# A change to a kernel

A Trainium2 kernel in raw Bass. Each change is traced through the code before it is run; then its result is given, and at the end why.

## The inputs

From the reference program:

~~~python
D_MODEL = 1024
BATCH = 1
SEQ = 256
DEPTH = 1
D_MIX = D_MODEL
ATT_HEADS = 8
ATT_KV_HEADS = 2
ATT_HEAD_DIM = D_MIX // 16
ATT_WIDTH = ATT_HEADS * ATT_HEAD_DIM
ATT_KV_WIDTH = ATT_KV_HEADS * ATT_HEAD_DIM
WINDOW = 128
MLSTM_HEADS = 4
MLSTM_WIDTH = D_MIX - ATT_WIDTH
MLSTM_HEAD_DIM = MLSTM_WIDTH // MLSTM_HEADS
MLSTM_CHUNK = 64
QK_CONV_WIDTH = 4
IN_COLS = ATT_WIDTH + 2 * ATT_KV_WIDTH + 4 * MLSTM_WIDTH + 2 * MLSTM_HEADS
X_HEADS = 4
X_HEAD_DIM = D_MODEL // X_HEADS
MEM_LEN = 256
D_FF = 2816
FFN_CONV_WIDTH = 3
RMS_EPS = 1e-6
NEG_BIG = -1e30
DEPTH_2 = 2
CHUNK = 64
N_A = max(1, DEPTH_2 // 2)
N_B = DEPTH_2 - N_A
GDN_HEADS = 8
GDN_HEAD_DIM = 128
GDN_WIDTH = GDN_HEADS * GDN_HEAD_DIM
CONV_WIDTH = 4
SB_HEADS = 16
SB_HEAD_DIM = 64
SB_WIDTH = SB_HEADS * SB_HEAD_DIM
Q_BLOCK = 128
EPS = 1e-6
_drawn_inputs = setup_inputs
def setup_inputs(seed=0):
    out = dict(first_inputs(seed))
    for name, value in second_inputs(seed + 1).items():
        if name != "x":
            out[name + "_2"] = value
    return out
def setup_inputs(seed=0):
    import zlib
    import numpy as np
    out = dict(_drawn_inputs(seed))
    spreads = {}
    factors = {'norm_mix_g': 6.434,
     'conv_qk_b': 8.0,
     'attn_sinks': 4.001,
     'norm_xattn_g': 8.0,
     'norm_mem_g': 8.0,
     'norm_ffn_g': 3.789,
     'conv_ffn_b': 5.439,
     'norm_final_g': 2.83,
     'norm_g_2': 8.0,
     'b_ada_2': 2.899,
     'a_log_a_2': 3.215,
     'o_gain_a_2': 8.0,
     'kv_norm_g_2': 8.0,
     'b_ada_kv_2': 8.0,
     'k_gain_2': 8.0,
     'q_gain_b_2': 8.0}
    for name, (base, spread) in spreads.items():
        noise = np.random.default_rng([zlib.crc32(name.encode()), seed]).standard_normal(out[name].shape)
        drawn = base * np.exp(spread * noise) if base else spread * noise
        out[name] = jnp.asarray(drawn.astype(out[name].dtype))
    for name, factor in factors.items():
        out[name] = (out[name] * factor).astype(out[name].dtype)
    return out
~~~

## The kernel

This version passes the check below. Parts that the changes do not touch are left out, as marked.

~~~python
from contextlib import ExitStack
import numpy as np
import concourse.bass as bass
from concourse import mybir
F32 = mybir.dt.float32
F32R = mybir.dt.float32r
ALU = mybir.AluOpType
ACT = mybir.ActivationFunctionType
AX = mybir.AxisListType.X
P = 128
T = 256
KC = 8
D = 1024
DFF = 2816
FC = DFF // P
EPS = 1e-6
BIG = 1e30
NRAW = 5
NHL = 3
NTR = 6
NPROJ = 3
PIECES = 4
LAG = 1
GROUPS = [(0, 1), (1, 2), (2, 4), (4, 6), (6, 8)]
LNEXP = "natural_log_exp_and_others"
VEC = {}
CON = {}
def _place(table, names):
    at = 0
    for name, n in names:
        table[name] = (at, n)
        at += n
    return at
NVEC = _place(VEC, [
# ... lines 35 to 38 left out
NCON = _place(CON, [
# ... lines 40 to 42 left out
CONR = {}
NCONR = _place(CONR, [("ident", 128), ("strict", 128), ("incl", 128)])
# ... lines 45 to 48 left out
    def put(name, a):
        at, n = CON[name]
        c[:a.shape[0], at:at + a.shape[1]] = a
# ... lines 52 to 73 left out
def query_columns():
    return np.concatenate([np.r_[j * 64:j * 64 + 64, (j + 4) * 64:(j + 4) * 64 + 64] for j in range(4)])
def unit_layout(w, kc, width):
    rows, cols = w.shape
    if kc == 8:
        a = w.reshape(8, P, cols // width, width)
        return a.transpose(2, 1, 0, 3).reshape(-1, P * kc * width)
    a = w.reshape(2, kc, P, cols // width, width)
    return a.transpose(3, 0, 2, 1, 4).reshape(-1, P * kc * width)
def unit_order():
    u = []
    def add(name, first, n=1, kc=8, w=256):
        for i in range(first, first + n):
            u.append((name, i, kc, w))
    ada = [("ada0", i) for i in range(12)] + [("adakv", i) for i in range(8)] + [("ada1", i) for i in range(12)]
    def mixed(name, first, n, every):
        for i in range(first, first + n):
            add(name, i)
            if every and i % every == every - 1:
                add(*ada.pop(0))
# ... lines 94 to 108 left out
        for part in range(3):
# ... lines 110 to 115 left out
    mixed("sbv", 0, 4, 1)
    assert not ada
    add("sbq", 0, 4)
    add("sbz", 0, 4)
    add("outb", 0, 4)
    return u
def is_ada(unit):
    return unit[0].startswith("ada")
COUNTED = {
    "hi": "hi", "lo": "lo", "unit": "unit", "ada": "ada", "adamm": "adamm", "adaadd": "adaadd",
    "sq": "sq", "sqadd": "sqadd", "ones": "ones", "rs": "rs",
    "xg": "norm_dve", "xm": "norm_dve", "xs": "norm_dve", "glo": "norm_dve", "fin": "norm_dve",
    "xa": "norm_act", "ghi": "norm_act",
    "aq": "proj_act", "ak": "proj_act", "cid": "proj_act", "csilu": "proj_act", "mo": "proj_act",
    "xk": "proj_act", "xq": "proj_act", "upid": "proj_act", "upsilu": "proj_act", "uphi": "proj_act",
    "gid": "proj_act", "gsilu": "proj_act", "za": "proj_act", "sbz": "proj_act", "szs": "proj_act",
    "av": "proj_dve", "ctap": "proj_dve", "mv": "proj_dve", "xv": "proj_dve", "res": "proj_dve",
    "uprs": "proj_dve", "uptap1": "proj_dve", "uptap2": "proj_dve", "upz": "proj_dve", "uplo": "proj_dve",
    "gtap": "proj_dve", "sbv": "proj_dve", "dacc": "proj_dve", "dsq": "proj_act",
# ... lines 135 to 158 left out
class Plan:
    def __init__(self):
        self.units = unit_order()
        self.jobs = []
        self.load = self.prep = self.unit = self.part = self.slots = self.piece = 0
        self.limit = 0
        self.loaded_free = set()
        self.slot_free = [True] * NHL
        self.lows, self.deferred, self.carried, self.late = [], [], [], []
# ... lines 168 to 173 left out
    def add(self, kind, *i):
        self.jobs.append((kind, *i))
        self.done.add((kind, *i))
    def at(self, name, i=0):
        return next(k for k, u in enumerate(self.units) if u[0] == name and u[1] == i)
    def load_units(self):
        while self.load < len(self.units) and (self.load < NRAW or self.load - NRAW in self.loaded_free):
            self.load += 1
    def pop_low(self):
        k, q = self.lows.pop(0)
        self.add("lo", k, q)
        if q == PIECES - 1:
            self.loaded_free.add(k)
            self.load_units()
    def flush_lows(self):
        while self.lows:
            self.pop_low()
    def can_prep(self, k):
        p = self.prep
        return p < len(self.units) and (p <= k or (p <= k + NRAW - 2 and self.real[p] - self.real[k] < NHL)) and (
            self.piece > 0 or is_ada(self.units[p]) or self.slot_free[self.slots % NHL])
# ... lines 195 to 209 left out
        self.add("hi", k, self.piece)
        self.lows.append((k, self.piece))
        if len(self.lows) > LAG:
            self.pop_low()
        self.piece += 1
        if self.piece == PIECES:
            self.piece = 0
            self.prep += 1
    def ada_part(self):
        k, part = self.carried[0]
        name, i = self.units[k][:2]
        if part == 3 and any(o[1] != name or o[2] % 2 == i % 2 for o in self.late):
            self.run_late(True)
        self.add("ada", k, part)
        self.carried[0][1] += 1
        if part == 3:
            self.carried.pop(0)
            self.loaded_free.add(k)
            self.load_units()
            self.late.append([6, name, i])
    def run_late(self, all_=False):
        for item in list(self.late):
            item[0] -= 1
            if item[0] > 0 and not all_:
                continue
            self.late.remove(item)
            self.add("adamm", item[1], item[2])
            self.add("adaadd", item[1], item[2])
    def step(self):
        k = self.unit
        name, i, kc, w = self.units[k]
        if is_ada(self.units[k]):
            self.carried.append([k, 0])
            self.prep = max(self.prep, k + 1)
            self.unit += 1
            return self.step() if self.unit < self.limit else None
        self.run_late()
        if self.part == 0:
            while self.prep <= k:
                self.prep_unit()
        while self.prep < len(self.units) and is_ada(self.units[self.prep]):
            self.prep += 1
        if self.can_prep(k):
            self.prep_unit()
        if self.deferred:
            self.deferred.pop(0)()
        if self.carried:
            self.ada_part()
        while self.lows and self.lows[0][0] <= k:
            self.pop_low()
        self.add("part", k, self.part)
        self.part += 1
        if self.part == 4:
            self.part = 0
            self.unit += 1
            self.slot_free[self.slot_of[k]] = True
            self.add("unit", k)
            if kc == 8 or i % 2:
                self.done.add((name + "!", i))
                self.handler[name](i)
    def run_to(self, k):
        self.limit = k
        while self.unit < k:
            self.step()
        while self.deferred:
            self.deferred.pop(0)()
    def blend(self, gens, width, limit, rate=1):
        self.limit = limit
        gens, active, parked = list(gens), [], []
        while gens or active or parked:
# ... lines 280 to 291 left out
            for _ in range(rate):
                if self.unit < limit:
                    self.step()
                    if self.unit == limit:
                        self.flush_lows()
    def stat(self, site, i):
        self.add("sq", site, i)
        self.add("sqadd", site, i)
    def rstd(self, site):
        self.flush_lows()
        self.add("ones", site)
        self.add("rs", site)
    def split_group(self, site, i):
        self.add("ghi", site, i)
        self.add("glo", site, i)
    def gain_steps(self, site):
        for i in range(len(GROUPS) + 1):
            if i < len(GROUPS):
                self.add("xg", site, i)
            if i:
                self.split_group(site, i - 1)
                yield
    def mod_steps(self, site):
        self.add("xm", site, 0)
        for i in range(len(GROUPS)):
            if i + 1 < len(GROUPS):
                self.add("xm", site, i + 1)
            self.add("xa", site, i)
            self.split_group(site, i)
            yield
    def make(self):
        add = self.add
# ... lines 324 to 334 left out
        def on_mqk(i):
            add("cid", i)
            def rest():
                add("ctap", i)
                if i == 3:
                    self.deferred.extend([lambda n=n: add("csilu", n) for n in range(4)])
            later(rest)
        def on_akv(i):
            add("ak")
            add("av")
# ... lines 345 to 361 left out
        def mem_norm():
            for i in range(4):
                self.stat("mem", i)
                yield
            yield
            self.rstd("mem")
            yield
            yield from self.gain_steps("mem")
# ... lines 370 to 411 left out
        def residual(name, site):
            def f(i):
                add("res", name, i)
                self.stat(site, i)
            return f
# ... lines 417 to 448 left out
        def on_xo(i):
            add("res", "xo", i)
            add("xs", i)
            if i < 3:
                self.stat("ffn", i)
# ... lines 454 to 458 left out
        def on_up(c):
            add("uprs", c)
            add("upid", c)
            def rest():
                add("upz", c)
                add("uphi", c)
                add("uplo", c)
            self.deferred.extend([lambda: add("uptap1", c), lambda: add("uptap2", c), lambda: add("upsilu", c), rest])
        def on_down(i):
            c = i // 2
            add("res", "down", c)
            add("dsq", c)
            add("dacc", c)
# ... lines 472 to 485 left out
        def on_qkva(u):
            add("gid", u)
            def rest():
                add("gtap", u)
                if u >= 8:
                    add("gsilu", u - 8)
            later(rest)
# ... lines 493 to 588 left out
        def norm_q():
            for _ in range(8):
                yield
            add("f_m", "b")
            yield from self.mod_steps("b")
        tail = []
        def head_norm(name):
            def f(i):
                def g():
                    add("h_sq", name, i)
                    yield
                    add("h_ones", name, i)
                    add("h_rs", name, i)
                    add("h_n", name, i)
                tail.append(g())
            return f
        def tails():
            while ("sbq!", 3) not in self.done or tail:
                for g in list(tail):
                    if next(g, "end") == "end":
                        tail.remove(g)
                yield
        def on_sbz(i):
            add("sbz", i)
            if i == 2:
                for n in range(3):
                    add("szs", n)
# ... lines 616 to 645 left out
class Own:
    def __init__(self, sem):
        self.sem = sem
        self.n = 0
    def mark(self, ins):
        ins.then_inc(self.sem, 1)
        self.n += 1
    @property
    def last(self):
        return self.sem, self.n
class Once:
    def __init__(self, e):
        self.e = e
        self.seen = {}
    def wait_ge(self, sem, n):
        if self.seen.get(sem.name, 0) < n:
            self.e.wait_ge(sem, n)
            self.seen[sem.name] = n
def program(nc, xT, memT, vec, con, conr, wg1, wg2, wst, wsd, outT):
    plan = Plan().make()
    units, jobs = plan.units, plan.jobs
# ... lines 667 to 672 left out
    SLOPES = [2.0 ** (-(h + 1)) for h in range(8)]
    ctx = ExitStack()
    with ctx:
        def sb(name, shape, dt=F32, c=ctx):
            return c.enter_context(nc.sbuf_tensor(name, shape, dt))
        def sem(name):
            return ctx.enter_context(nc.semaphore(name))
        S = {n: sem("s_" + n) for n in sorted(set(COUNTED.values()))}
        s_raw = [sem(f"s_raw{i}") for i in range(NRAW)]
        s_in = {n: sem("s_in_" + n) for n in ("x0", "x1", "x2", "x3", "mem", "vec", "con", "con2", "conr", "g")}
        s_out = sem("s_out")
        own_act, own_dve, own_pool = sem("s_own_act"), sem("s_own_dve"), sem("s_own_pool")
        def on(*job):
            return S[COUNTED[job[0]]], rank[job]
        def tick(kind):
            return S[COUNTED[kind]], 1
        def landed(name):
            return s_in[name], 32 if name == "g" else 16
        def arrived(k):
            return s_raw[k % NRAW], 16 * (k // NRAW + 1)
        def at(name, i=0):
            return plan.at(name, i)
        def unit_done(name, i):
            return on("unit", at(name, i))
        ps = [ctx.enter_context(nc.psum_tensor(f"ps{i}", [P, 512], F32))[:, :] for i in range(8)]
        raw = [sb(f"raw{i}", [P, 2048]) for i in range(NRAW)]
        whi = [sb(f"whi{i}", [P, 2048], F32R) for i in range(NHL)]
        wlo = [sb(f"wlo{i}", [P, 2048], F32R) for i in range(NHL)]
        cst = sb("cst", [P, NCON])
        crt = sb("crt", [P, NCONR], F32R)
        vc = sb("vc", [P, NVEC])
        x = sb("x", [P, KC, T])
        tmp = sb("tmp", [P, KC, T])
        p0hi = sb("p0hi", [P, KC, T], F32R)
        p0lo = sb("p0lo", [P, KC, T], F32R)
        g1 = sb("g1", [P, KC, 8])
        g2 = sb("g2", [P, KC, 16])
        cact = sb("cact", [P, 8])
        mod = sb("mod", [P, 64])
        R0, R1, R2 = (sb(f"rows{i}", [8, 512]) for i in range(3))
        cols = sb("cols", [P, 64])
        sm = sb("sm", [P, 72])
        tr = [sb(f"tr{i}", [P, 512])[:, :] for i in range(NTR)]
        rs = sb("rs", [P, T])
        acc = sb("acc", [P, T])
        aacc = sb("aacc", [P, 2, T])
        ph = ExitStack()
        m_x = sb("m_x", [P, KC, T], c=ph)
        p1hi = sb("p1hi", [P, KC, T], F32R, ph)
        p1lo = sb("p1lo", [P, KC, T], F32R, ph)
        xk = sb("xk", [P, KC, T], c=ph)
        pa = ExitStack()
        aqT = sb("aqT", [P, 4, T], c=pa)
        akT = sb("akT", [P, T], c=pa)
        av = sb("av", [P, 2, P], c=pa)
# ... lines 728 to 757 left out
        def V(name, i=0, n=1, p=P):
            a = VEC[name][0]
            return vc[0:p, a + i:a + i + n]
        def C(name, a=0, b=None, p=P):
            a0, n = CON[name]
            return cst[0:p, a0 + a:a0 + (n if b is None else b)]
        def CR(name):
            a0, n = CONR[name]
            return crt[:, a0:a0 + n]
        ident, ones = C("ident"), C("ones")
        def flat(a):
            return a.rearrange("p a b -> p (a b)")
        def rep(a, n):
            return a.unsqueeze(1).broadcast_to([a.shape[0], n, a.shape[1]])
# ... lines 772 to 776 left out
        IN = {"aq": (p0hi, p0lo, "mix"), "akv": (p0hi, p0lo, "mix"), "mqk": (p0hi, p0lo, "mix"),
# ... lines 778 to 783 left out
        NORM = {"mix": (x, "g_mix", p0hi, p0lo), "mem": (m_x, "g_mem", p1hi, p1lo), "x": (x, "g_x", p0hi, p0lo),
                "ffn": (x, "g_ffn", p0hi, p0lo), "a": (x, None, p0hi, p0lo), "kv": (x, None, q1hi, q1lo),
                "b": (x, None, p0hi, p0lo)}
        MOD = {"a": (8, 0), "kv": (56, 48), "b": (32, 24)}
        def group_of(c):
            return next(i for i, (a, b) in enumerate(GROUPS) if a <= c < b)
        def ready(name, c):
            site = IN[name][2]
            if site:
                return on("glo", site, group_of(c))
            return {"wout": lambda: on("w_lo", c) if c < 4 else on("m_lo", c - 4), "xo": lambda: on("c_lo", c // 2),
                    "down": lambda: on("uplo", c), "outa": lambda: on("d_olo", c // 2),
                    "outb": lambda: on("k_lo", c)}[name]()
        FREES = {"aq": "aq", "akv": "av", "mqk": "ctap", "mv": "mv", "mo": "mo", "xk": "xk", "xv": "xv", "xq": "xq",
                 "up": "uprs", "qkva": "gtap", "za": "za", "sbv": "sbv", "sbz": "sbz", "outb": "resb"}
        def frees(name, i):
            if name == "akv":
                return on("av")
            if name in ("wout", "xo", "down", "outa"):
                return on("res", name, i // 2 if name == "down" else i)
            if name in ("sbk", "sbq"):
                return on("h_n", name[2], i)
            return on(FREES[name], i)
        groups = [u[:2] for u in units if not is_ada(u) and (u[2] == 8 or u[1] % 2)]
        turn = {g: n for n, g in enumerate(groups)}
        def bank_of(name, i):
            return ps[turn[name, i] % NPROJ]
        def sq_tile(site, i):
            if site == "mem":
                return flat(xk[:, 2 * i:2 * i + 2, :])
            return tr[4 + i % 2]
        stats = ps[7]
        order_ = {}
# ... lines 817 to 820 left out
        def _(e):
            def load(name, dst, src):
                e.dma_start(dst, src).then_inc(s_in[name], 16)
            na = nb = 0
            load("vec", vc[:, :], vec)
            for i in range(4):
                load(f"x{i}", x[:, 2 * i:2 * i + 2, :], xT[:, 2 * i:2 * i + 2, :])
            load("con", cst[:, 0:NCON0], con[:, 0:NCON0])
            for k, (name, i, kc, w) in enumerate(units):
                if k == 3:
                    load("conr", crf, conr)
                    load("con2", cst[:, NCON0:], con[:, NCON0:])
                    load("g", g1[:, :, :], wg1)
                    load("g", g2[:, :, :], wg2)
                if k == 5:
                    load("mem", m_x[:, :, :], memT)
                if kc == 8:
                    src = wst[na]
                    na += 1
                else:
                    src = wsd[nb]
                    nb += 1
                if k >= NRAW:
                    if is_ada(units[k - NRAW]):
                        e.wait_ge(*on("ada", k - NRAW, 3))
                    else:
                        e.wait_ge(*on("lo", k - NRAW, 3))
                e.dma_start(raw[k % NRAW][:, 0:kc * w], src).then_inc(s_raw[k % NRAW], 16)
            for i in range(4):
                e.wait_ge(*on("resb", i))
                e.dma_start(outT[:, 2 * i:2 * i + 2, :], x[:, 2 * i:2 * i + 2, :]).then_inc(s_out, 16)
            e.wait_ge(s_out, 64)
        @block.gpsimd
        def _(pool):
            e, own = Once(pool), Own(own_pool)
            for kind, *i in jobs:
                if kind == "ada":
                    k, part = i
                    a = aacc[:, units[k][1] % 2, :]
                    r = raw[k % NRAW][:, :].rearrange("p (k w) -> p k w", k=KC)
                    two = r[:, 2 * part:2 * part + 2, :]
                    c2 = cact[:, 2 * part:2 * part + 2].unsqueeze(2).broadcast_to([P, 2, T])
                    if part == 0:
                        e.wait_ge(*arrived(k))
                        e.wait_ge(*on("csilu", "c"))
                        pool.tensor_tensor(two, two, c2, ALU.mult).then_inc(*tick("ada"))
                        continue
                    own.mark(pool.tensor_tensor(two, two, c2, ALU.mult))
                    e.wait_ge(*own.last)
                    e.wait_ge(*on("ada", k, part - 1))
                    ins = pool.tensor_tensor(r[:, 0:2, :], r[:, 0:2, :], two, ALU.add)
                    if part == 3:
                        own.mark(ins)
                        e.wait_ge(*own.last)
                        name, n = units[k][:2]
                        before = [j for j in jobs[:order_["ada", k, 3]] if j[0] == "adamm" and j[2] % 2 == n % 2]
                        if before:
                            e.wait_ge(*on(*before[-1]))
                        ins = pool.tensor_tensor(a, r[:, 0, :], r[:, 1, :], ALU.add)
                    ins.then_inc(*tick("ada"))
        @block.scalar
        def _(act):
            e, own = Once(act), Own(own_act)
            table = {"lnexp": False}
            def lnexp():
                if not table["lnexp"]:
                    act.preload_act_table_set(LNEXP)
                    table["lnexp"] = True
            def silu(out, in_, f=ACT.Silu):
                table["lnexp"] = False
                return act.activation(out, in_, f)
            e.wait_ge(*landed("vec"))
            silu(cact[:, :], V("c", 0, 8)).then_inc(*tick("csilu"))
            for kind, *i in jobs:
                if kind == "hi":
                    k, q = i
                    kc, w = units[k][2:]
                    per = -(-kc // PIECES)
                    a, b = q * per * w, min(kc, (q + 1) * per) * w
                    n = real[k] - 1
                    e.wait_ge(*arrived(k))
                    if n >= NHL:
                        e.wait_ge(S["unit"], n - NHL + 1)
                    act.activation(whi[n % NHL][:, a:b], raw[k % NRAW][:, a:b], ACT.Copy).then_inc(*tick("hi"))
                elif kind == "sq":
                    site, n = i
                    if site == "mix":
                        e.wait_ge(*landed(f"x{n}"))
                    elif site == "mem":
                        e.wait_ge(*landed("mem"))
                    elif site == "ffn" and n == 3:
                        e.wait_ge(*on("xs", n))
                    else:
                        e.wait_ge(*on("res", {"x": "wout", "ffn": "xo", "kv": "outa"}[site], n))
# ... lines 915 to 918 left out
                elif kind == "rs":
                    site, = i
                    e.wait_ge(*on("ones", site))
                    e.wait_ge(*landed("con"))
                    if site == "x":
# ... lines 924 to 934 left out
                elif kind == "ghi":
# ... lines 936 to 944 left out
                    if site in ("x", "ffn", "a", "b"):
                        e.wait_ge(*unit_done(*{"x": ("wout", 3), "ffn": ("xo", 3), "a": ("down", 15), "b": ("outa", 3)}[site]))
                    act.activation(flat(hi[:, c0:c1, :]), flat(tmp[:, c0:c1, :]), ACT.Copy).then_inc(*tick("ghi"))
                elif kind == "xa":
                    site, n = i
                    A, B = MOD[site]
# ... lines 951 to 957 left out
                elif kind == "aq":
                    n, = i
                    e.wait_ge(*unit_done("aq", n))
                    act.activation(flat(aqT[:, 2 * n:2 * n + 2, :]), bank_of("aq", n), ACT.Copy, scale=0.125).then_inc(*tick("aq"))
                elif kind == "ak":
                    e.wait_ge(*unit_done("akv", 0))
                    act.activation(akT[:, :], bank_of("akv", 0)[:, 0:T], ACT.Copy).then_inc(*tick("ak"))
                elif kind == "cid":
                    n, = i
# ... lines 967 to 973 left out
                elif kind == "csilu" and i != ["c"]:
                    n, = i
                    v = flat(mqk[:, 2 * n:2 * n + 2, :])
                    e.wait_ge(*on("ctap", n))
                    silu(v, v).then_inc(*tick("csilu"))
                elif kind == "mo":
                    n, = i
                    e.wait_ge(*unit_done("mo", n))
                    e.wait_ge(*on("cr"))
                    silu(flat(smo[:, 2 * n:2 * n + 2, :]), bank_of("mo", n), ACT.Sigmoid).then_inc(*tick("mo"))
                elif kind == "xk":
                    n, = i
                    e.wait_ge(*unit_done("xk", n))
                    act.activation(flat(xk[:, 2 * n:2 * n + 2, :]), bank_of("xk", n), ACT.Copy).then_inc(*tick("xk"))
                elif kind == "xq":
                    n, = i
                    e.wait_ge(*unit_done("xq", n))
                    act.activation(flat(xq[:, 2 * n:2 * n + 2, :]), bank_of("xq", n), ACT.Copy, scale=0.0625).then_inc(*tick("xq"))
                elif kind == "upid":
                    c, = i
# ... lines 994 to 996 left out
                elif kind == "upsilu":
                    c, = i
                    g = tr[c % 3][:, 0:T]
                    e.wait_ge(*on("uptap2", c))
                    silu(g, g).then_inc(*tick("upsilu"))
                elif kind == "uphi":
                    c, = i
                    e.wait_ge(*on("upz", c))
                    act.activation(zhi[:, c, :], tr[3 + c % 3][:, 0:T], ACT.Copy).then_inc(*tick("uphi"))
                elif kind == "dsq":
                    c, = i
# ... lines 1008 to 1177 left out
                elif kind == "d_t0":
                    n_, = i
                    e.wait_ge(*on("d_utp", n_))
                    if n_ >= 2:
                        e.wait_ge(*on("d_o", n_ - 2))
                    act.activation(flat(Tm[n_ % 2][:, :, :]), ps[3 + 2 * (n_ % 2)], ACT.Copy).then_inc(*tick("d_t0"))
                elif kind == "d_v0c":
                    n_, = i
                    e.wait_ge(*on("d_v0", n_))
                    act.activation(flat(Xm[n_ % 2][:, 0:2, :]), ps[4 + 2 * (n_ % 2)][:, 0:T], ACT.Copy).then_inc(*tick("d_v0c"))
                elif kind == "d_qexp":
                    n_, = i
# ... lines 1190 to 1192 left out
                elif kind == "d_v1c":
                    n_, = i
                    e.wait_ge(*on("d_v1", n_))
                    act.activation(flat(Xm[n_ % 2][:, 2:4, :]), ps[4 + 2 * (n_ % 2)][:, 0:T], ACT.Copy).then_inc(*tick("d_v1c"))
                elif kind == "d_osq":
                    n_, = i
# ... lines 1199 to 1208 left out
                elif kind == "d_ohi":
                    n_, = i
                    e.wait_ge(*on("d_oz", n_))
                    e.wait_ge(*unit_done("za", 3))
                    act.activation(flat(p0hi[:, 2 * n_:2 * n_ + 2, :]), flat(qT[:, 2 * n_:2 * n_ + 2, :]), ACT.Copy).then_inc(*tick("d_ohi"))
                elif kind == "h_sq":
                    name, n = i
# ... lines 1216 to 1220 left out
                elif kind == "h_rs":
# ... lines 1222 to 1227 left out
                    e.wait_ge(*own.last)
                    act.activation(t, t, ACT.Exp, scale=-0.5).then_inc(*tick("h_rs"))
                elif kind == "k_log":
                    j, hh = i
# ... lines 1232 to 1246 left out
                elif kind == "k_hi":
                    j, = i
                    e.wait_ge(*on("k_z", j))
                    e.wait_ge(*unit_done("sbv", 3))
                    act.activation(q1hi[:, j, :], bq[:, j, :], ACT.Copy).then_inc(*tick("k_hi"))
        @block.vector
        def _(v):
            e, own = Once(v), Own(own_dve)
            def stt(out, a, s, b, op0, op1):
                return v.scalar_tensor_tensor(out=out, in0=a, scalar=s, in1=b, op0=op0, op1=op1)
            def low(lo, src, hi):
                return v.tensor_tensor(lo, src, hi.bitcast(F32), ALU.subtract)
            for kind, *i in jobs:
                if kind == "lo":
                    k, q = i
                    kc, w = units[k][2:]
                    per = -(-kc // PIECES)
                    a, b = q * per * w, min(kc, (q + 1) * per) * w
                    n = real[k] - 1
                    e.wait_ge(*on("hi", k, q))
                    low(wlo[n % NHL][:, a:b], raw[k % NRAW][:, a:b], whi[n % NHL][:, a:b]).then_inc(*tick("lo"))
                elif kind == "adaadd":
                    name, n = i
                    col, bname = {"ada0": (0, "b_ada0"), "ada1": (24, "b_ada1"), "adakv": (48, "b_kv")}[name]
                    e.wait_ge(*on("adamm", name, n))
                    v.tensor_tensor(mod[:, col + 2 * n:col + 2 * n + 2], stats[:, T:T + 2], V(bname, 2 * n, 2), ALU.add).then_inc(*tick("adaadd"))
                elif kind == "sqadd":
                    site, n = i
                    s = sq_tile(site, n)
                    e.wait_ge(*on("sq", site, n))
                    if n == 0:
                        if site != "mix":
                            e.wait_ge(*on("ones", {"mem": "mix", "x": "mem", "ffn": "x", "kv": "ffn"}[site]))
                        v.tensor_tensor(acc[:, :], s[:, 0:T], s[:, T:2 * T], ALU.add).then_inc(*tick("sqadd"))
                    else:
# ... lines 1282 to 1312 left out
                elif kind == "glo":
# ... lines 1314 to 1316 left out
                    e.wait_ge(*on("ghi", site, n))
                    low(flat(lo[:, c0:c1, :]), flat(tmp[:, c0:c1, :]), flat(hi[:, c0:c1, :])).then_inc(*tick("glo"))
                elif kind == "fin":
                    e.wait_ge(*on("f_rs"))
# ... lines 1321 to 1362 left out
                elif kind == "res":
# ... lines 1364 to 1370 left out
                    if name == "outa":
                        e.wait_ge(*on("adaadd", "ada0", 11))
                        for m in range(2):
                            c = 2 * n + m
# ... lines 1375 to 1447 left out
                    own.mark(v.tensor_tensor_scan(R1[0:4, 0:T], C("ones", 0, 1, p=4).broadcast_to([4, T]), R0[0:4, T:2 * T], 0.0,
                                                  ALU.mult, ALU.add))
# ... lines 1450 to 1475 left out
                        own.mark(v.tensor_tensor_scan(R2[:, b * P:(b + 1) * P], C("ones", 0, 1, p=8).broadcast_to([8, P]),
                                                      R1[:, T + b * P:T + (b + 1) * P], 0.0, ALU.mult, ALU.add))
# ... lines 1478 to 1600 left out
                elif kind == "d_u0":
                    n_, = i
                    A_, U_ = Am[n_ % 2], Um[n_ % 2]
# ... lines 1604 to 1658 left out
                elif kind == "h_n":
                    name, n = i
                    dst = bk if name == "k" else bq
                    e.wait_ge(*on("h_rs", name, n))
                    stt(flat(dst[:, 2 * n:2 * n + 2, :]), bank_of("sb" + name, n), V(name + "_gain"), tr[4 + n % 2], ALU.mult, ALU.mult).then_inc(*tick("h_n"))
                elif kind == "k_sp":
# ... lines 1665 to 1675 left out
                    e.wait_ge(*(on("sbz", 3) if j >= 6 else on("szs", j // 2)))
                    v.tensor_tensor(bq[:, j, :], bq[:, j, :], bz[:, j, :], ALU.mult).then_inc(*tick("k_z"))
                elif kind == "k_lo":
                    j, = i
                    e.wait_ge(*on("k_hi", j))
                    low(q1lo[:, j, :], bq[:, j, :], q1hi[:, j, :]).then_inc(*tick("k_lo"))
        @block.tensor
        def _(t):
            e = Once(t)
            stat = []
            def stats_free():
                if stat:
                    e.wait_ge(*on(*stat[-1]))
            for kind, *i in jobs:
                if kind == "part":
                    k, part = i
                    name, n, kc, w = units[k]
                    hi, lo, _ = IN[name]
                    wh = whi[(real[k] - 1) % NHL][:, 0:kc * w].rearrange("p (k w) -> p k w", k=kc)
# ... lines 1695 to 1702 left out
                    for c in range(part * per, min(part * per + per, kc)):
                        e.wait_ge(*on("lo", k, c // per))
                        e.wait_ge(*ready(name, k0 + c))
                        ax = ((hi, wh), (lo, wh), (hi, wl))
# ... lines 1707 to 1711 left out
                            ops += [(bank[:, T + m * P:T + (m + 1) * P], a[:, c, m * P:(m + 1) * P], b[:, c, P:2 * P])
                                    for m in range(2) for a, b in ax]
                        else:
                            ops = [(bank[:, m * T:(m + 1) * T], b[:, c, m * P:(m + 1) * P], a[:, k0 + c, :])
                                   for m in range(w // P) for a, b in ax]
                        for q, (o, a, b) in enumerate(ops):
                            ins = t.matmul(o, a, b, start=first and q == 0, stop=last and q == len(ops) - 1, skip_group_check=True)
                    if part == 3:
                        ins.then_inc(*tick("unit"))
                elif kind == "adamm":
                    name, n = i
                    k = at(name, n)
                    e.wait_ge(*on("ada", k, 3))
                    stats_free()
                    stat.append(("adaadd", name, n))
                    for m in range(2):
                        ins = t.matmul(stats[:, T + m:T + m + 1], aacc[:, n % 2, m * P:(m + 1) * P], ones[:, 0:1], start=True, stop=True)
                    ins.then_inc(*tick("adamm"))
                elif kind == "ones":
                    site, = i
                    e.wait_ge(*on("sqadd", site, 3))
                    e.wait_ge(*landed("con"))
                    stats_free()
                    stat.append(("rs", site))
                    t.matmul(stats[:, 0:T], ones, acc[:, :], start=True, stop=True).then_inc(*tick("ones"))
                elif kind == "f_ones":
                    e.wait_ge(*on("dacc", 7))
                    t.matmul(ps[3], ones, acc2[:, :], start=True, stop=True).then_inc(*tick("f_ones"))
                elif kind == "g_mm":
                    bank, g, w = (ps[5], g1, 8) if i == [1] else (ps[3], g2, 16)
# ... lines 1742 to 1819 left out
                elif kind == "m_qk":
                    h, = i
                    e.wait_ge(*on("csilu", 3))
                    if h:
                        e.wait_ge(*on("m_mul", h - 1))
                    t.matmul(ps[4][:, 0:T], mqk[:, 4 + h, 0:P], mqk[:, h, :], start=True, stop=True)
                    t.matmul(ps[4][:, T:384], mqk[:, 4 + h, P:T], mqk[:, h, P:T], start=True, stop=True).then_inc(*tick("m_qk"))
                elif kind == "m_et":
                    h, = i
                    if h:
                        e.wait_ge(*on("m_eexp", h - 1))
                    t.matmul(ps[5][:, 0:T], C("ident", h, h + 1, p=4).broadcast_to([4, P]), R2[0:4, T:2 * T], start=True, stop=True).then_inc(*tick("m_et"))
                elif kind == "m_nd":
                    h, = i
# ... lines 1834 to 1975 left out
                elif kind == "d_o":
                    n_, = i
                    X_, A_, T_ = Xm[n_ % 2], Am[n_ % 2], Tm[n_ % 2]
# ... lines 1979 to 1986 left out
                elif kind == "d_oones":
                    n_, = i
                    e.wait_ge(*on("d_osq", n_))
                    t.matmul(ps[4 + 2 * (n_ % 2)], ones, tr[3 * (n_ % 2)], start=True, stop=True).then_inc(*tick("d_oones"))
                elif kind == "h_ones":
                    name, n = i
                    e.wait_ge(*on("h_sq", name, n))
                    e.wait_ge(*landed("con2"))
                    stats_free()
                    stat.append(("h_rs", name, n))
                    t.matmul(stats, C("blk"), tr[4 + n % 2], start=True, stop=True).then_inc(*tick("h_ones"))
                elif kind == "k_qk":
                    j, hh = i
                    base, bank = 64 * hh, ps[3 + 2 * (j % 2) + hh]
                    kk, qq = bk[base:base + 64, j, :], bq[base:base + 64, j, :]
                    e.wait_ge(*on("h_n", "k", 3))
                    e.wait_ge(*on("h_n", "q", j // 2))
                    if j >= 2:
                        e.wait_ge(*(on("k_exp", j - 2, 1) if hh else on("k_cp", j - 2)))
# ... lines 2006 to 2026 left out
def kernel(**inp):
# ... lines 2028 to 2030 left out
    def colsof(v, n):
        return np.ascontiguousarray(np.asarray(v).reshape(n, P).T)
    vec = np.zeros((P, NVEC), np.float32)
    def put(name, a):
        at, n = VEC[name]
        a = np.asarray(a)
        vec[:a.shape[0], at:at + a.shape[1]] = a
# ... lines 2038 to 2048 left out
    def taps(w):
        k, c = w.shape
        return w.reshape(k, c // P, P).transpose(2, 1, 0).reshape(P, -1)
# ... lines 2052 to 2057 left out
    put("k_gain", np.tile(f["k_gain_2"].reshape(64, 1), (2, 1)))
    put("q_gain", np.tile(f["q_gain_b_2"].reshape(64, 1), (2, 1)))
# ... lines 2060 to 2085 left out
    def act_layout(a):
        return np.ascontiguousarray(a.reshape(T, KC, P).transpose(2, 1, 0))
    def gate_layout(w):
        return np.ascontiguousarray(w.reshape(KC, P, -1).transpose(1, 0, 2))
# ... lines 2090 to 2095 left out
    args = [nc.dram_tensor(n, a.shape, F32, kind="ExternalInput").ap() for n, a in arrays.items()]
    args.append(nc.dram_tensor("outT", (P, KC, T), F32, kind="ExternalOutput").ap())
# ... lines 2098 to 2102 left out
~~~

## The check

Each version is built for the chip and then run in the instruction-level simulator with its race detector on. The run must end, and the outputs must be finite and agree with the reference within bounds. A version can fail by a data race, a semaphore race, a deadlock, NaN or inf, wrong values, a read of memory that it has not written, or a refusal by the build. The simulator fills memory that was never written with NaN and refuses most reads of bytes that still belong to an earlier tile.

## Change 1, to the kernel above

~~~diff
--- before.py
+++ after.py
@@ -122,7 +122,8 @@
 def is_ada(unit):
     return unit[0].startswith("ada")
 COUNTED = {
-    "hi": "hi", "lo": "lo", "unit": "unit", "ada": "ada", "adamm": "adamm", "adaadd": "adaadd",
+    "hi": "hi", "lo": "lo", "unit": "unit", "adarow": "adarow", "adacp": "adacp", "adacol": "adacol",
+    "adaadd": "adaadd",
     "sq": "sq", "sqadd": "sqadd", "ones": "ones", "rs": "rs",
     "xg": "norm_dve", "xm": "norm_dve", "xs": "norm_dve", "glo": "norm_dve", "fin": "norm_dve",
     "xa": "norm_act", "ghi": "norm_act",
@@ -216,30 +217,26 @@
             self.piece = 0
             self.prep += 1
     def ada_part(self):
-        k, part = self.carried[0]
-        name, i = self.units[k][:2]
-        if part == 3 and any(o[1] != name or o[2] % 2 == i % 2 for o in self.late):
-            self.run_late(True)
-        self.add("ada", k, part)
-        self.carried[0][1] += 1
-        if part == 3:
-            self.carried.pop(0)
-            self.loaded_free.add(k)
-            self.load_units()
-            self.late.append([6, name, i])
+        k = self.carried.pop(0)
+        self.run_late(True)
+        self.add("adarow", k)
+        self.add("adacp", k)
+        self.loaded_free.add(k)
+        self.load_units()
+        self.late.append([3, k])
     def run_late(self, all_=False):
         for item in list(self.late):
             item[0] -= 1
             if item[0] > 0 and not all_:
                 continue
             self.late.remove(item)
-            self.add("adamm", item[1], item[2])
-            self.add("adaadd", item[1], item[2])
+            self.add("adacol", item[1])
+            self.add("adaadd", *self.units[item[1]][:2])
     def step(self):
         k = self.unit
         name, i, kc, w = self.units[k]
         if is_ada(self.units[k]):
-            self.carried.append([k, 0])
+            self.carried.append(k)
             self.prep = max(self.prep, k + 1)
             self.unit += 1
             return self.step() if self.unit < self.limit else None
@@ -681,7 +678,7 @@
         s_raw = [sem(f"s_raw{i}") for i in range(NRAW)]
         s_in = {n: sem("s_in_" + n) for n in ("x0", "x1", "x2", "x3", "mem", "vec", "con", "con2", "conr", "g")}
         s_out = sem("s_out")
-        own_act, own_dve, own_pool = sem("s_own_act"), sem("s_own_dve"), sem("s_own_pool")
+        own_act, own_dve, zeroed = sem("s_own_act"), sem("s_own_dve"), sem("s_zeroed")
         def on(*job):
             return S[COUNTED[job[0]]], rank[job]
         def tick(kind):
@@ -707,7 +704,7 @@
         p0lo = sb("p0lo", [P, KC, T], F32R)
         g1 = sb("g1", [P, KC, 8])
         g2 = sb("g2", [P, KC, 16])
-        cact = sb("cact", [P, 8])
+        cact = sb("cact", [P, KC, 32])
         mod = sb("mod", [P, 64])
         R0, R1, R2 = (sb(f"rows{i}", [8, 512]) for i in range(3))
         cols = sb("cols", [P, 64])
@@ -715,7 +712,7 @@
         tr = [sb(f"tr{i}", [P, 512])[:, :] for i in range(NTR)]
         rs = sb("rs", [P, T])
         acc = sb("acc", [P, T])
-        aacc = sb("aacc", [P, 2, T])
+        arow = sb("arow", [P, T])
         ph = ExitStack()
         m_x = sb("m_x", [P, KC, T], c=ph)
         p1hi = sb("p1hi", [P, KC, T], F32R, ph)
@@ -842,7 +839,7 @@
                     nb += 1
                 if k >= NRAW:
                     if is_ada(units[k - NRAW]):
-                        e.wait_ge(*on("ada", k - NRAW, 3))
+                        e.wait_ge(*on("adarow", k - NRAW))
                     else:
                         e.wait_ge(*on("lo", k - NRAW, 3))
                 e.dma_start(raw[k % NRAW][:, 0:kc * w], src).then_inc(s_raw[k % NRAW], 16)
@@ -852,32 +849,7 @@
             e.wait_ge(s_out, 64)
         @block.gpsimd
         def _(pool):
-            e, own = Once(pool), Own(own_pool)
-            for kind, *i in jobs:
-                if kind == "ada":
-                    k, part = i
-                    a = aacc[:, units[k][1] % 2, :]
-                    r = raw[k % NRAW][:, :].rearrange("p (k w) -> p k w", k=KC)
-                    two = r[:, 2 * part:2 * part + 2, :]
-                    c2 = cact[:, 2 * part:2 * part + 2].unsqueeze(2).broadcast_to([P, 2, T])
-                    if part == 0:
-                        e.wait_ge(*arrived(k))
-                        e.wait_ge(*on("csilu", "c"))
-                        pool.tensor_tensor(two, two, c2, ALU.mult).then_inc(*tick("ada"))
-                        continue
-                    own.mark(pool.tensor_tensor(two, two, c2, ALU.mult))
-                    e.wait_ge(*own.last)
-                    e.wait_ge(*on("ada", k, part - 1))
-                    ins = pool.tensor_tensor(r[:, 0:2, :], r[:, 0:2, :], two, ALU.add)
-                    if part == 3:
-                        own.mark(ins)
-                        e.wait_ge(*own.last)
-                        name, n = units[k][:2]
-                        before = [j for j in jobs[:order_["ada", k, 3]] if j[0] == "adamm" and j[2] % 2 == n % 2]
-                        if before:
-                            e.wait_ge(*on(*before[-1]))
-                        ins = pool.tensor_tensor(a, r[:, 0, :], r[:, 1, :], ALU.add)
-                    ins.then_inc(*tick("ada"))
+            pool.memset(cact[:, :, :], 0.0).then_inc(zeroed, 1)
         @block.scalar
         def _(act):
             e, own = Once(act), Own(own_act)
@@ -890,7 +862,8 @@
                 table["lnexp"] = False
                 return act.activation(out, in_, f)
             e.wait_ge(*landed("vec"))
-            silu(cact[:, :], V("c", 0, 8)).then_inc(*tick("csilu"))
+            e.wait_ge(zeroed, 1)
+            silu(cact[:, :, 0], V("c", 0, 8)).then_inc(*tick("csilu"))
             for kind, *i in jobs:
                 if kind == "hi":
                     k, q = i
@@ -902,6 +875,10 @@
                     if n >= NHL:
                         e.wait_ge(S["unit"], n - NHL + 1)
                     act.activation(whi[n % NHL][:, a:b], raw[k % NRAW][:, a:b], ACT.Copy).then_inc(*tick("hi"))
+                elif kind == "adacp":
+                    k, = i
+                    e.wait_ge(*on("adarow", k))
+                    act.activation(arow[:, :], stats[:, T:2 * T], ACT.Copy).then_inc(*tick("adacp"))
                 elif kind == "sq":
                     site, n = i
                     if site == "mix":
@@ -1268,7 +1245,7 @@
                 elif kind == "adaadd":
                     name, n = i
                     col, bname = {"ada0": (0, "b_ada0"), "ada1": (24, "b_ada1"), "adakv": (48, "b_kv")}[name]
-                    e.wait_ge(*on("adamm", name, n))
+                    e.wait_ge(*on("adacol", at(name, n)))
                     v.tensor_tensor(mod[:, col + 2 * n:col + 2 * n + 2], stats[:, T:T + 2], V(bname, 2 * n, 2), ALU.add).then_inc(*tick("adaadd"))
                 elif kind == "sqadd":
                     site, n = i
@@ -1682,7 +1659,7 @@
         @block.tensor
         def _(t):
             e = Once(t)
-            stat = []
+            stat, ada = [], []
             def stats_free():
                 if stat:
                     e.wait_ge(*on(*stat[-1]))
@@ -1718,15 +1695,26 @@
                             ins = t.matmul(o, a, b, start=first and q == 0, stop=last and q == len(ops) - 1, skip_group_check=True)
                     if part == 3:
                         ins.then_inc(*tick("unit"))
-                elif kind == "adamm":
-                    name, n = i
-                    k = at(name, n)
-                    e.wait_ge(*on("ada", k, 3))
-                    stats_free()
-                    stat.append(("adaadd", name, n))
+                elif kind == "adarow":
+                    k, = i
+                    r = raw[k % NRAW]
+                    e.wait_ge(*arrived(k))
+                    e.wait_ge(*on("csilu", "c"))
+                    if ada:
+                        e.wait_ge(*on("adaadd", *ada[-1]))
+                    if stat and stat[-1][0] == "h_rs":
+                        stats_free()
+                    ada.append(units[k][:2])
+                    for c in range(KC):
+                        g = 32 * (c % 4)
+                        ins = t.matmul(stats[g:g + 32, T:2 * T], cact[:, c, :], r[:, c * T:(c + 1) * T], start=c < 4, stop=c >= 4)
+                    ins.then_inc(*tick("adarow"))
+                elif kind == "adacol":
+                    k, = i
+                    e.wait_ge(*on("adacp", k))
                     for m in range(2):
-                        ins = t.matmul(stats[:, T + m:T + m + 1], aacc[:, n % 2, m * P:(m + 1) * P], ones[:, 0:1], start=True, stop=True)
-                    ins.then_inc(*tick("adamm"))
+                        ins = t.matmul(stats[:, T + m:T + m + 1], arow[:, m * P:(m + 1) * P], ones[:, 0:1], start=True, stop=True)
+                    ins.then_inc(*tick("adacol"))
                 elif kind == "ones":
                     site, = i
                     e.wait_ge(*on("sqadd", site, 3))
@@ -1993,6 +1981,7 @@
                     e.wait_ge(*on("h_sq", name, n))
                     e.wait_ge(*landed("con2"))
                     stats_free()
+                    e.wait_ge(*on("adaadd", *ada[-1]))
                     stat.append(("h_rs", name, n))
                     t.matmul(stats, C("blk"), tr[4 + n % 2], start=True, stop=True).then_inc(*tick("h_ones"))
                 elif kind == "k_qk":
~~~

### Trace

1. The diff, hunk by hunk.
- `COUNTED`: `ada` and `adamm` give way to the semaphores `adarow`, `adacp`, `adacol`.
- `ada_part`, `run_late`, `step`: each ada unit adds `adarow`, `adacp`, and three steps later `adacol`, `adaadd`; `carried` holds plain `k`.
- `own_pool` becomes `zeroed`.
- `cact` becomes `[P, KC, 32]`; `aacc` becomes `arow` `[P, T]`.
- The sync queue reloads `raw[k % NRAW]` after `adarow` of unit `k - NRAW`.
- GpSimd keeps only a memset of `cact`.
- ScalarE: `silu` into `cact[:, :, 0]` after `zeroed`; new `adacp` copies `stats[:, T:2*T]` (bank `ps[7]`) into `arow`.
- VectorE: `adaadd` waits on `adacol`.
- TensorE: list `ada`; new `adarow` and `adacol` write `ps[7]`; `stats_free()` and `stat.append(("adaadd", ...))` of `adamm` are removed.
- `h_ones` gains a wait on the last `adaadd`.

2. Is `cact` written before it is read? The memset increments `zeroed` to 1, ScalarE waits for it and for `vec`, then writes column 0 of each of the 8 chunks. `adarow` waits `on("csilu", "c")`. All 256 elements per partition are written, in order. The output `cact[:, :, 0]` is `[128, 8]` with step 32, matching `V("c", 0, 8)`.

3. Does `adarow` compute the right sum? The loop, with `g = 32 * (c % 4)`:
- c=0: partitions 0–31, start; c=1: 32–63, start; c=2: 64–95, start; c=3: 96–127, start.
- c=4..7: partitions 0, 32, 64, 96 again, no start, stop.
The stationary operand is `[128, 32]`, the moving one `[128, 256]`, and the output `[32, 256]` fits within one bank. The Trainium skill, page "PSUM — Partial Sum Buffer", states that a first matmul clears the bits of its bank only on the quadrants it writes, so c=1 does not clear the bits of c=0. Row 0 of quadrant j holds chunk j plus chunk j+4, and rows 1–31 hold zero. `adacol` multiplies `arow[:, m*P:(m+1)*P]` by `ones[:, 0:1]`, summing 128 partitions: all eight chunks. The arithmetic matches the old path.

4. Are the operands legal? Operands are fp32 in SBUF, outputs fp32 in PSUM starting at partitions 0, 32, 64, 96, the allowed column-tile positions. All eight matmuls share row position 0, so the warning about different row tiles in one bank does not apply. How the builder treats four groups open in one bank without `skip_group_check`, the Trainium skill does not say; the verdict is not rested on it. SBUF use changes by +992 bytes for `cact` and −1024 bytes for `arow` against `aacc`, a net fall of 32 bytes per partition.

5. Is the ada chain ordered within itself? For the first ada unit k: `adarow` waits for `arrived(k)`; `adacp` waits `adarow` k; `adacol` waits `adacp` k; `adaadd` waits `adacol` k. For the next unit k', `ada_part` calls `run_late(True)` first, so `adacol` and `adaadd` of k stand before `adarow` k' in `jobs`, and `adarow` k' waits `on("adaadd", *ada[-1])`. That covers the overwrite of `stats[:, T:T+2]` and, through the chain, the overwrite of `arow`. The reload of `raw` waits on the increment attached to the eighth matmul; matmuls complete in program order. The last unit, `ada1` 11, has its late jobs added by a later `step`. Each wait names an earlier job, so the printed lines show no cycle.

6. Which waits left with the removed block? The old `adamm` called `stats_free()`, which waited for the last reader of `ps[7]` (`rs`, `h_rs` or `adaadd`), and appended `("adaadd", name, n)` so that the next `ones` or `h_ones` waited for that read. After the change:
- `adarow` calls `stats_free()` only `if stat and stat[-1][0] == "h_rs"`; an `rs` entry is skipped.
- `adacol` has no wait on `stat` at all.
- `ones` still calls `stats_free()`, but `stat` now holds only `rs` and `h_rs`; it waits on no `adacp` or `adaadd`.
- `h_ones` gains a wait on `ada[-1]`.

7. Are `ones`/`rs` and the ada jobs still kept apart? In bytes they are: `ones` writes `stats[:, 0:T]`, which `rs` consumes (its read line is left out; `stat.append(("rs", site))` marks it as the reader), and the ada jobs use columns 256–511. In banks they are not: `ps[7]` is `[128, 512]` fp32, 2048 bytes per partition, one bank. The same page states that two engines on one bank and quadrant collide even at disjoint columns, reads against reads included. All these accesses span the four quadrants.

8. Does such a pair meet without order? The 32 ada units are interleaved with weight units up to `mixed("sbv", 0, 4, 1)`, while `ones` runs for the sites mix, mem, x, ffn and kv, so ada jobs stand on both sides of the middle sites. The exact interleaving is in lines left out (`unit_order`, `blend`, `make`). Two cases from the printed lines:
- `ones` site s, then `rs` s on ScalarE, then a `step` adds `adarow` k or `adacol` k. TensorE waits `arrived(k)`, `csilu`, the previous `adaadd`, or `adacp` k. None names `rs` s. An `adacol` k whose `adacp` k precedes `rs` s in ScalarE order writes the bank while `rs` reads it. An indirect order through a `part` waiting on `lo` and a later `hi` can exist only where such a `hi` follows `rs`.
- `adarow` k, `adacp` k, then `rstd` adds `ones`. It waits `sqadd` site 3, `con` and the previous `rs`. When the last `sq` of that site precedes `adacp` k, as in `mem_norm`, which yields twice between the last `stat` and `rstd`, none of these waits orders the matmul after the read by `adacp`, though another wait of TensorE in the left-out lines may.
A third pair is `rs` on ScalarE against `adaadd` on VectorE, both reading `ps[7]`; `adaadd` waits only on `adacol`. Each `step` can now issue a whole ada unit with its late jobs pending for three steps, so these windows are frequent.

9. Is `h_ones` safe? It writes the whole bank and waits `on("adaadd", *ada[-1])`. Were `adaadd` of `ada[-1]` still in `late` when `h_ones` is added, TensorE would wait for a job that needs a later `adacol` on its own queue. Whether the `sbk` head norms fall in such a window depends on lines left out. In the other direction an `adacol` is ordered after its `adarow`, which waits on `h_rs`. This would come late in the kernel, after the sites of step 8.

10. Weighing. Values, initialisation, space and the ada chain hold. The fault shown by the printed lines is the loss of the bank guard between `ones`/`rs` and `adarow`/`adacp`/`adacol`/`adaadd` on `ps[7]`, met first around the mem or x site. A deadlock at `h_ones` is only possible and comes later; a builder refusal rests on nothing printed. The forecast is a data race, a PSUM bank conflict on `ps[7]`.

Verdict before the run: it fails with a data race (chance of passing: 27 in 100).

### Result

The version failed with a data race.

~~~text
PsumBankConflict: PSUM bank conflict (core 0): Activation READ(ps7) and the earlier PE WRITE(ps7) both use PSUM bank 7, partitions 0-31, and nothing orders them: the earlier instruction is PE instruction #371 and engine Activation is only synchronized with PE instructions through #356.
Prior Instruction I-4768 :  PE Matmult wait:S[s_adacp]>=1 out=[dt.float32@ps7_set+256:[[512, 128], [1, 1]]] in=[dt.float32@cst_set+136:[[1800, 128], [1, 1]], dt.float32@arow_set:[[256, 128], [1, 128]]] start_tensor_calc=True stop_tensor_calc=True tile_size=(128, 128) tile_position=(0, 0) 
Current Instruction I-476 : ACT Activation wait:S[s_ones]>=2 out=[dt.float32@rs_set:[[256, 128], [1, 256]]] in=[dt.float32@ps7_set:[[512, 128], [1, 256]], dt.float32@cst_set:[[1800, 128], [1, 1]], 0.0009765625, 0] func=ActivationFunctionType.Ln  update:S[s_own_act]++1
~~~

## Trying a fix

Step 8 found this fault: the first `adacol` (`S[s_adacp]>=1`, PE #371) writes `ps7_set+256` without waiting for the `rs` that reads `ps7_set` after `S[s_ones]>=2`, which covers PE only through #356. Every reader belongs in `stat`; step 9's wait in `h_ones` then becomes needless.

~~~diff
--- before.py
+++ after.py
@@ -1703,6 +1703,6 @@
                     if ada:
                         e.wait_ge(*on("adaadd", *ada[-1]))
-                    if stat and stat[-1][0] == "h_rs":
-                        stats_free()
+                    stats_free()
+                    stat.append(("adacp", k))
                     ada.append(units[k][:2])
                     for c in range(KC):
@@ -1713,4 +1713,6 @@
                     k, = i
                     e.wait_ge(*on("adacp", k))
+                    stats_free()
+                    stat.append(("adaadd", *units[k][:2]))
                     for m in range(2):
                         ins = t.matmul(stats[:, T + m:T + m + 1], arow[:, m * P:(m + 1) * P], ones[:, 0:1], start=True, stop=True)
@@ -1982,5 +1984,4 @@
                     e.wait_ge(*landed("con2"))
                     stats_free()
-                    e.wait_ge(*on("adaadd", *ada[-1]))
                     stat.append(("h_rs", name, n))
                     t.matmul(stats, C("blk"), tr[4 + n % 2], start=True, stop=True).then_inc(*tick("h_ones"))
~~~

Each writer of `ps7` now waits for the last reader, which also separates the readers on ScalarE and VectorE. Each reader job directly follows its writer in `jobs`, so the new waits close no cycle. `h_ones` may overwrite the row once `adacp` has copied it, and no longer waits for an `adaadd` that may come later. No space is added. The left-out schedule and left-out readers of `mod` could still hide a second fault; passing is the likelier outcome. Chance of passing: 86 in 100.

The patched version passed the check.

The run confirms that the build accepts the patched version and that no race, deadlock or wrong value shows in the simulator; it was not run on a chip. The patch cures the fault and gives up overlap that the bank rule forbids. No run tested the removal of the `h_ones` wait alone, so a deadlock there is unproven. The `ada[-1]` wait kept in `adarow` is now redundant, since `stat` holds each `adaadd`.

## Why change 1 failed

The deciding rule is in the Trainium skill, page "PSUM — Partial Sum Buffer": two engines may not use one bank and quadrant at once, even at different addresses. In the passing kernel `adamm` wrote the same columns behind `stats_free()` and appended `adaadd` to `stat`; the change dropped both. On a chip an overlap would, by that page, raise `PSUM_COLLISION` and corrupt the read (not run).

The trace in hindsight. Steps 6, 7 and the first case of step 8 decide the result and hold. That the pair of step 8 meets, and at which site, rested on the left-out parts of `make`, `blend` and `unit_order`; the message settles that it meets, likely at `mem`. Step 5's remark on `ada1` 11 and step 6's list of what `stat` holds also rested on left-out lines. The doubt of step 4 is settled: the build accepted the four groups. The patched version keeps the same matmuls and passes, which supports step 3 in the simulator. The deadlock of step 9 was neither shown nor ruled out for the failing version; the patched version no longer has the wait it rested on.

To carry over. When a change replaces a job that writes a shared PSUM bank, check that each new TensorE writer is ordered after the last reader of that bank and quadrant, directly or through a chain of waits, and that the next writer there is ordered after the new writer's own reader. Disjoint columns in one bank and quadrant are no protection.
